# A change to a kernel

A Trainium2 kernel in raw Bass. Each change is traced through the code before it is run; then its result is given, and at the end why.

## The inputs

From the reference program:

~~~python
D_MODEL = 1024
BATCH = 1
SEQ = 512
DEPTH = 1
MIX_WIDTH = D_MODEL
POOL_WIDTH = D_MODEL // 4
POOL_WINDOWS = (2, 4, 8, 16)
POOL_GROUP = POOL_WIDTH // len(POOL_WINDOWS)
HEAD_DIM = 64
ATTN_WIDTH = MIX_WIDTH - POOL_WIDTH
N_HEADS = ATTN_WIDTH // HEAD_DIM
DILATED_CONFIGS = ((128, 1), (512, 4), (2048, 16))
BLOCK = 128
ROPE_THETA = 10000.0
IN_WIDTH = POOL_WIDTH + 3 * ATTN_WIDTH
_FF_RAW = -(-8 * D_MODEL // 3)
D_FF = ((_FF_RAW + 255) // 256) * 256
EPS = 1e-6
CHUNK = 64
Q_BLOCK = 128
H_DIFF = 4
H_FOX = 6
H_CHUNK = 6
N_PREV_CHUNKS = 8
REL_CLIP = 128
D_FF_2 = 2816
CONV_WIDTH = 3
PLE_DIM = 256
NEG_INF = -1e30
W_DIFF = H_DIFF * HEAD_DIM
W_FOX = H_FOX * HEAD_DIM
W_CHUNK = H_CHUNK * HEAD_DIM
MIX_WIDTH_2 = W_DIFF + W_FOX + W_CHUNK
IN_SIZES = (W_DIFF,) * 5 + (W_FOX,) * 3 + (H_FOX,) + (W_CHUNK,) * 3
IN_COLS = sum(IN_SIZES)
IN_SPLITS = tuple(int(c) for c in np.cumsum(IN_SIZES)[:-1])
_drawn_inputs = setup_inputs
def setup_inputs(seed=0):
    out = dict(first_inputs(seed))
    for name, value in second_inputs(seed + 1).items():
        if name != "x":
            out[name + "_2"] = value
    return out
def setup_inputs(seed=0):
    import zlib
    import numpy as np
    out = dict(_drawn_inputs(seed))
    spreads = {}
    factors = {'qk_gain_2': 3.888,
     'lam_params_2': 8.0,
     'subln_gain_2': 5.3,
     'rel_bias_2': 8.0,
     'conv_b_2': 6.306,
     'ln_ple_2': 38.568,
     'ln_ffn_2': 3.699}
    for name, (base, spread) in spreads.items():
        noise = np.random.default_rng([zlib.crc32(name.encode()), seed]).standard_normal(out[name].shape)
        drawn = base * np.exp(spread * noise) if base else spread * noise
        out[name] = __import__('jax').numpy.asarray(drawn.astype(out[name].dtype))
    for name, factor in factors.items():
        out[name] = (out[name] * factor).astype(out[name].dtype)
    return out
~~~

## The kernel

This version passes the check below. Parts that the changes do not touch are left out, as marked.

~~~python
from contextlib import ExitStack
import numpy as np
import concourse.bass as bass
from concourse import mybir
P = 128
S = 512
T = S // P
D = 1024
KB = D // P
FF = 2816
MT = FF // P
HD = 64
# ... lines 13 to 37 left out
POOL_PARTS = 4
# ... lines 39 to 56 left out
def norm_steps(b):
    if b == 0:
        return [("pre", 0), ("pre", 1), ("hook", 0), ("turned", 0), ("pre", 2), ("turned", 1), ("pre", 3), ("turned", 2),
                ("turned", 3)]
    first = [("post", 0), ("post", 1), ("pre", 0), ("pre", 1), ("hook", 0)]
    if b == 4:
        return first + [("post", 2), ("turned", 0), ("post", 3), ("pre", 2), ("turned", 1), ("pre", 3), ("turned", 2),
                        ("hook", 1), ("turned", 3)]
    return first + [("turned", 0), ("turned", 1), ("post", 2), ("post", 3), ("hook", 1), ("pre", 2), ("pre", 3),
                    ("turned", 2), ("turned", 3)]
# ... lines 67 to 90 left out
SHIFTS = [{"act": {"S": 0.6, "T": -0.12, "out_rows": -1.8, "split": -0.42, "values": -0.12},
           "all": {"N": -0.12, "PV": 1.24, "T": -0.12, "mean": 1.5},
           "dve": {"out_rows": -0.88, "split_rest": -0.3},
           "pool": {"N": 0.6, "mean": -2.42, "pool_d": -0.9, "split_lo": -1.2}},
          {"act": {"S": 0.12, "exp": 0.72, "od_square": 0.9, "out_rows": 0.3},
           "all": {"PV": -1.0, "values": 0.18},
           "dve": {"N": -0.78, "turn": 0.42},
           "pool": {"N": -0.6, "zeros": -5.6}}]
class Slots:
    RANK = {kind: i for i, kind in enumerate((
        "split", "exp", "proj", "poolproj", "values", "square", "early rows", "zeros", "N", "N2", "mix",
        "split_lo", "out", "mixT", "T", "T2", "early sum", "S", "E", "PV", "PVd", "decay", "poolmix",
        "od_square", "combine", "table", "mask", "widen", "mean", "pool_d", "decay_ln", "decay_log", "decay_abs", "lam_sum",
        "lam_exp", "lam", "sum", "rows", "turn", "split_rest", "out_rows"))}
# ... lines 105 to 109 left out
    def add(self, n, *steps):
        self.at.setdefault(n, []).extend(steps)
    def in_order(self):
        self.pos = {}
        for n in sorted(self.at):
            for i, s in enumerate(self.at[n]):
                self.pos[s] = n + 0.02 * self.rank(s) + 1e-5 * i
        return sorted(self.pos, key=self.pos.get)
def mixer_plan(chunks, units, diff_maps, tables, outs, late):
    b = int(diff_maps > 0)
    slots, first = Slots({k for k, chunk in enumerate(chunks) if chunk[0] == "d"}), {}
    n = loads = 0
    def low_parts(load, n, shared):
        for i, later in enumerate((0, 0) if shared else ((0, 1, 2, 2), (0, 0, 0, 1))[b]):
            slots.add(n + later, ("split_lo", load, i))
        if shared:
            slots.add(n + 1, ("split_rest", load, 1))
    for k, chunk in enumerate(chunks):
        first[k] = n
        if k == 0 and diff_maps:
            for i, tile in enumerate(FIRST_TILES):
# ... lines 131 to 138 left out
        for half in range(1 if chunk[0] == "pool" else 2):
            loads += 1
            for i in range(2):
                slots.add(n + i + 0, ("split", loads, i))
            low_parts(loads, n, diff_maps and loads >= 12)
            for t in range(2 * POOL_PARTS if chunk[0] == "pool" else T):
                slots.add(n, ("poolproj", k, t // POOL_PARTS, t % POOL_PARTS) if chunk[0] == "pool" else ("proj", k, half, t))
                n += 1
    end = n
    slots.add(6, ("zeros",))
    ready = {}
    if not diff_maps:
        slots.add(first[2], ("lam_sum",))
        slots.add(first[2] + 2, ("lam_exp",))
        slots.add(first[2] + 4, ("lam",))
    for k, chunk in enumerate(chunks):
        kind = chunk[0]
        if kind == "pool":
            n = first[k] + POOL_PARTS
            for m in range(2):
                for step in [("widen", m, j) for j in range(2 + 2 * m)] + [("mean", m, 0), ("mean", m, 1), ("pool_d", m)]:
                    slots.add(n, step)
                    n += 1
                slots.add(n + 2, ("poolmix", m))
            continue
        normed = kind in ("d", "fox", "chk")
        for t in range(T):
            n = first[k] + T + t
            if kind in ("qkv", "fox", "chk"):
                slots.add(n + 0, ("values", k, t))
            if normed:
                slots.add(n, ("square", k, t))
                slots.add(n + 0, ("sum", k, t))
            slots.add(n + {"d": 2, "fox": 1, "chk": 1}.get(kind, 0), ("rows", k, t))
        if chunk == ("fox", 0):
            slots.add(n + 2, ("decay_abs",))
            slots.add(n + 3, ("decay_ln",), ("decay_log",))
            slots.add(n + 5, ("decay",))
        if kind in ATTENDED:
            queries = n + {"d": 3, "fox": 2, "chk": 2}.get(kind, (2, 1)[b])
            keys = queries + (kind == "d")
            slots.add(queries, ("turn", k, 0))
            slots.add(keys, ("turn", k, 1))
            ready[maps_of(chunk)[0] // 2] = keys + (4 if chunk == ("fox", 0) else 2)
    at = -1
    for n, (m, t) in enumerate(units):
        at = max(at + 1, ready[m // 2])
        slots.add(at, ("S", m, t))
        for step in tables.get(n, ()):
            slots.add(at + 1, step)
        if m >= diff_maps:
            slots.add(at + 1, ("N", m, t))
            slots.add(at + 4, ("T", m, t))
            slots.add(at + 4, ("E", m, t))
            if t == 0:
                slots.add(at + 0 + (6 if diff_maps or m == units[-1][0] else 7 if m == units[-1][0] - 4 else 5), ("PV", m))
        else:
            slots.add(at + 1, ("exp", m, t))
        if m < diff_maps and m % 2:
            slots.add(at + 1, ("N2", m // 2, t))
            slots.add(at + 2, ("mix", m // 2, t))
            slots.add(at + (4, 5)[b], ("T2", m // 2, t))
            if t == 0 and m % 4 == 3:
                n = max(at + 5, end + 1) + m // 4
                slots.add(n, ("PVd", m // 4), ("od_square", m // 4), ("combine", m // 4))
                slots.add(n + (5, 2)[m // 4], ("mixT", m // 4))
    for j in range(2):
        for k in range(RB):
            slots.add(first[8 + j] + 4 + 2 * k if diff_maps else end - 4 + 2 * j + k, ("out_rows", j, k))
        slots.add(end, ("split", loads + 1, j))
        if diff_maps:
            slots.add(end, ("split_lo", loads + 1, j))
        else:
            slots.add(end + 1 + j, ("split_rest", loads + 1, j))
    if diff_maps:
        slots.add(end, ("split_rest", loads + 1, 1))
    for i, n in enumerate(outs):
        slots.add(end + n, ("out", i // 2, i % 2))
    steps = slots.in_order()
    pos = slots.pos
    for i, (step, mark) in enumerate(late):
        pos[step] = pos[mark] - 1e-3 + 1e-6 * i if mark in pos else 1e6 + i
# ... lines 221 to 229 stand in the diff
    units = sum([units_of(c) for c in chunks if c[0] in ATTENDED], [])
    late = [(("out", 0, 2), ("poolmix", 1)), (("out", 0, 3), None), (("out", 1, 2), None), (("out", 1, 3), None)]
    return chunks, units, mixer_plan(chunks, units, 0, {}, (0, 2, 4, 6), late)
def block2_plan():
    chunks = [("fox", i) for i in range(3)] + [("chk", i) for i in range(3)] + [("d", h) for h in range(4)] + [("dv",)]
    units = sum([units_of(c) for c in chunks if c[0] in ATTENDED], [])
    tables = {}
    for i in range(2, 10):
        n = units.index((12 + i if i < 8 else 2 * (i - 8) + 1, 0))
        tables.setdefault(n, []).append(("table", i))
        if i < 6:
            tables.setdefault(n + 2, []).append(("mask", i))
    late = [(("out", 0, 2), ("mixT", 1)), (("out", 1, 2), ("mixT", 1)), (("out", 0, 3), None), (("out", 1, 3), None)]
    return chunks, units, mixer_plan(chunks, units, 8, tables, (1, 3, 4, 6), late)
class Counts:
    def __init__(self, steps, base):
        self.of, self.n = {}, dict(base)
        for s in steps:
            self.of[s] = dict(self.n)
            kind = s[0]
            if kind in ("proj", "out") or kind == "poolproj" and s[3] == POOL_PARTS - 1:
                self.n["product"] += 1
            if kind == "rows" or kind == "poolproj" and s[3] == POOL_PARTS - 1:
                self.n["bank"] += 1
            if kind in ("turn", "PV", "PVd", "mixT", "decay", "poolmix"):
                self.n["shared"] += 1
            if kind in ("turn", "S", "sum", "E", "N", "N2", "mix", "PV", "out_rows"):
                self.n[kind] += 1
            if kind in ("T", "T2"):
                self.n["turned"] += 1
# ... lines 260 to 267 stand in the diff
    N_OUT, N_DOWN, N_UP = D // (RB * P), MT // RB, 2 * (MT // 2)
    N_ROWS = N_OUT - 2
    C_OUT1 = 2 * PAIRS + 1
    C_UP1 = C_OUT1 + N_OUT
    C_DOWN1 = C_UP1 + 4
    C_MIX2 = C_DOWN1 + N_DOWN
    C_OUT2 = C_MIX2 + 2 * len(chunks2)
    C_UP2 = C_OUT2 + N_OUT
    C_DOWN2 = C_UP2 + 2 * WHOLE
    C_PP = C_DOWN2 + N_DOWN
    C_GATE = C_PP + 1
    C_END = C_GATE + GATE_LOADS
    G_OUT1 = n1.n["product"] - 2 * T
    G_UP1 = G_OUT1 + T * N_OUT
    G_DOWN1 = G_UP1 + 8
    G_MIX2 = G_DOWN1 + T * N_DOWN
    n2 = Counts(steps2, {**n1.n, "product": G_MIX2})
    G_OUT2 = n2.n["product"] - 2 * T
    G_UP2 = G_OUT2 + T * N_OUT
    G_DOWN2 = G_UP2 + 4 * WHOLE
    G_PP = G_DOWN2 + T * N_DOWN
    G_GATE = G_PP + T
    class Mixer:
        pass
    mixers = []
    for b, (cnt, steps, chunks, units, c0, norm) in enumerate(((n1, steps1, chunks1, units1, 0, 0),
                                                               (n2, steps2, chunks2, units2, C_MIX2, 2))):
        m = Mixer()
        m.b, m.cnt, m.steps, m.chunks, m.c0, m.norm = b, cnt, steps, chunks, c0, norm
        m.c_out = (C_OUT1, C_OUT2)[b]
        m.orders = (orders1, orders2)[b]
        m.g_out = cnt.n["product"] - 2 * T
        m.unit = {s[1:]: cnt.of[s]["S"] for s in steps if s[0] == "S"}
        m.chunk_of_map = {map_: k for k, c in enumerate(chunks) if c[0] in ATTENDED for map_ in maps_of(c)}
        m.loads, m.load_at, m.consumed, m.bank_free, m.work_free, m.ring_at = [], {}, [], {}, {}, {}
        bank_free, work_free = {}, 0
        for k, chunk in enumerate(chunks):
            for half in range(1 if chunk[0] == "pool" else 2):
                m.load_at[k, half] = len(m.loads)
                m.loads.append((k, KH * half, KB if chunk[0] == "pool" else KH))
                last = ("poolproj", k, 1, POOL_PARTS - 1) if chunk[0] == "pool" else ("proj", k, half, T - 1)
                m.consumed.append(cnt.of[last]["product"] + 1)
            for t in range(2 if chunk[0] == "pool" else T):
                m.bank_free[k, t] = bank_free.get(t)
                bank_free[t] = cnt.of[("poolproj", k, t, POOL_PARTS - 1) if chunk[0] == "pool" else ("rows", k, t)]["bank"] + 1
            m.work_free[k] = work_free
            if chunk[0] in ATTENDED:
                work_free = cnt.of["turn", k, 1]["shared"] + 1
                m.ring_at[k] = len(m.ring_at)
        m.bank_end = bank_free
        m.values_hi = {}
        for s in steps:
            if s[0] == "values":
                m.values_hi[s[1:]] = len(m.values_hi) + 1 + 24 * b
        m.buffer_free, turned = {}, {}
        for s in steps:
            if s[0] == "T":
                turned[m.unit[s[1:]]] = cnt.of[s]["turned"] + 1
            if s[0] == "T2":
                turned[m.unit[2 * s[1] + 1, s[2]]] = cnt.of[s]["turned"] + 1
        for key, u in m.unit.items():
            m.buffer_free[key] = turned.get(u - NPROB)
        m.mixed_free = {m.unit[2 * s[1], s[2]] + NPROB: cnt.of[s]["mix"] + 1 for s in steps if s[0] == "mix"}
        m.pt_set, m.pt_free, users = {}, {}, []
        for map_, t in units:
            diff = b == 1 and map_ < 8
            if t == T - 1 and not diff:
                m.pt_set[map_] = len(users) % 2
# ... lines 336 to 352 stand in the diff
    for m in mixers:
        for n, (k, kb0, kbs) in enumerate(m.loads):
            dmas[m.c0 + n] = len(columns(m.chunks[k]))
    def raw_count(c):
        return 16 * sum(dmas[c % 2:c + 1:2])
    def more_dmas(b, slot):
        first = (C_UP1, C_UP2)[b]
        c = first + (slot - first) % 2
        return raw_count(c) - (8 * c + 16 - 8 * (c % 2))
    def turn_of(mx, k, key):
        base = 6 * (mx.ring_at[k] % 2) + key
        return P * key, (base, base + 3), {"qkv": 0, "d": 0, "fox": 2, "chk": 4}[mx.chunks[k][0]] + key
    def tile_of_map(mx, m):
        return 6 * (mx.ring_at[mx.chunk_of_map[m]] % 2) + 3 * (m % 2)
    def ring_free(mx, k):
        earlier = [j for j, at_ in mx.ring_at.items() if at_ == mx.ring_at[k] - 2]
        return mx.unit[maps_of(mx.chunks[earlier[0]])[1], 0] + 1 if earlier else 0
    def value_pair(mx, k):
        return {"qkv": 0, "fox": 0, "chk": 3}[mx.chunks[k][0]] + mx.chunks[k][1]
    def pair_map(mx, pair):
        return 8 * mx.b + 2 * pair
    def table_of_map(m):
        return 6 + m // 2 if m < 8 else None if m < 14 else m - 14
    def mix_place(mx, m):
        return 2 + (m - 8 * mx.b) // 2, HD * (m % 2)
    def sum_column(h, t):
        return 2 * T * (h // 2) + 2 * t + h % 2
    def td_blocks(t):
        first = (9, 7, 4, 0)[t]
        return slice(first, first + t + 1)
    with ExitStack() as ctx:
        def sb(name, shape, dt=F32):
            return ctx.enter_context(nc.sbuf_tensor(name, shape, dt))
        def sem(name):
            return ctx.enter_context(nc.semaphore(name))
        x = sb("x", [P, T, D])
        h_hi = sb("h_hi", [P, KB, S], F32R)
        h_lo = sb("h_lo", [P, KB, S], F32R)
        w_raw = sb("w_raw", [P, 2, CHUNK])
        w_hi = sb("w_hi", [P, 2, CHUNK], F32R)
        w_lo = sb("w_lo", [P, 2, CHUNK], F32R)
        ident = sb("ident", [P, P])
        nid = sb("nid", [P, 6], F32R)
        y_ss = sb("y_ss", [P, 2 * T])
        y_rs = sb("y_rs", [P, 2 * T])
        x_ss = sb("x_ss", [P, 5 * T])
        x_rs = sb("x_rs", [P, 5 * T])
        den = sb("den", [P, 8])
        neg_max = sb("neg_max", [P, 8])
        rden = sb("rden", [P, 8])
        qk_ss = sb("qk_ss", [P, 4, 4])
        qk_rs = sb("qk_rs", [P, 4, 4])
        half_neg = sb("half_neg", [P, 2 * T])
        gcol = sb("gcol", [P, 8])
        lam = sb("lam", [P, 8])
        den_c = sb("den_c", [P, 2 * T])
        rs_c = sb("rs_c", [P, 2 * T])
        den_d = sb("den_d", [P, 4 * T])
        gate_bias = sb("gate_bias", [P, 6])
        pool_inv = sb("pool_inv", [P, 2, 16])
        pool_gain = sb("pool_gain", [P, 2])
        decay = sb("decay", [P, 2, T, 6])
        arena_kib = 108
        sb("spare", [P, 97])
        sb("arena", [P, int(arena_kib * KIB) // 4])
        arena_start = nc.sbuf_base - int(arena_kib * KIB)
        ps = ctx.enter_context(nc.psum_tensor("ps", [P, 8, 512], F32))
        def at(name, kib, shape, dt=F32):
            assert kib * KIB + int(np.prod(shape[1:])) * 4 <= arena_kib * KIB, name
            return nc.alloc_sbuf_tensor_at(name, shape, dt, offset=arena_start + int(kib * KIB))
        hid = at("hid", 0, [P, MT, S])
        st_hi = at("st_hi", 44, [P, 2, RB, S], F32R)
        st_lo = at("st_lo", 52, [P, 2, RB, S], F32R)
        y_scaled = at("y_scaled", 60, [P, 2, D])
        h_tok = at("h_tok", 68, [P, 2, D])
        junk = at("junk", 76, [P, D])
        act_gate = at("act_gate", 80, [P, 2, S])
        act_val = at("act_val", 84, [P, 2, S])
        p_tok = at("p_tok", 88, [P, T, 256])
        pT = at("pT", 92, [P, RB, S])
# ... lines 433 to 440 left out
        w_sum = [at(f"w_sum{i}", kib, [P, KH, P]) for i, kib in enumerate((56, 58, 104, 106))]
        p1, p35, p5 = (at(name, kib, [P, 2, HALF]) for name, kib in (("p1", 88), ("p35", 90), ("p5", 92)))
        t_sums = [at(f"t_sum{i}", 20 + 4 * i, [P, KH, HALF]) for i in range(4)]
        t_hi = [at(f"t_hi{i}", kib, [P, KH, HALF], F32R) for i, kib in enumerate((60, 68, 76))]
        t_lo = [at(f"t_lo{i}", kib, [P, KH, HALF], F32R) for i, kib in enumerate((64, 72, 84))]
        t3_lo = at("t3_lo", 88, [P, KH, HALF], F32R)
        t4_hi = at("t4_hi", 98.5, [P, KH, HALF], F32R)
        t4_lo = [at(f"t4_lo{i}", kib, [P, KH // 2, HALF], F32R) for i, kib in enumerate((96, 106))]
# ... lines 449 to 451 left out
        mixT = at("mixT", 0, [P, KB, S])
        work = at("work", 16, [P, T, CW])
        vs = at("vs", 20, [P, 3, T, 2, P], F32R)
        out_hi = [[at(f"out_hi{b}{j}", kib, [P, RB, S], F32R) for j, kib in enumerate(((24, 58), (24, 20))[b])] for b in range(2)]
        out_lo = [[at(f"out_lo{b}{j}", kib, [P, RB, S], F32R) for j, kib in enumerate(((66, 62), (28, 36))[b])] for b in range(2)]
# ... lines 457 to 459 left out
        pt_hi = at("pt_hi", 82, [P, 2, 13, P], F32R)
        pt_lo = at("pt_lo", 95, [P, 2, 13, P], F32R)
# ... lines 462 to 515 left out
        biased = sem("biased")
# ... lines 517 to 591 left out
        def gate_pieces(j, t):
            return [(i, at_, wide, G_GATE + T * j + t + (1 if at_ == 0 else 2))
                    for i, (c, t2, at_, wide) in enumerate(GATE_PIECES) if j == 2 * c + 1 and t == t2]
# ... lines 595 to 685 left out
        def _(sp):
# ... lines 687 to 707 left out
            def out_chunks(w, c0, b):
                for j, c in enumerate(OUT_ORDER[b]):
                    load(c0 + j, (c0 + j) % 2, rows(w)[c], rows=True)
            def mixed_pairs(w, c0):
# ... lines 712 to 721 left out
                with sp.Fori(1, N_MIXED) as q:
                    for half, (sem_, value) in enumerate(((gate_w_sums, 4 * q), (gate_w_lo, gate_pieces_done(q - 1, 2)))):
# ... lines 724 to 728 left out
            def blocks(gate, up):
                for i in range(2):
                    for e, w in enumerate((gate, up)):
                        load(C_UP1 + 2 * i + e, (C_UP1 + e) % 2, cols(w, CW * i))
                for e, w in enumerate((gate, up)):
                    sp.wait_ge(lo_done, 4 * (C_UP1 + e + 3))
                    sp.dma_start(by_cols((C_UP1 + e) % 2)[0], cols(w, 2 * CW)).then_inc(raw_block[e], 16)
                with sp.Fori(1, N_BLOCK // 2) as i:
                    for e, w in enumerate((gate, up)):
# ... lines 738 to 789 left out
            for i, (c, t, at_, wide) in enumerate(GATE_PIECES):
# ... lines 791 to 795 left out
        def _(pool):
# ... lines 797 to 833 left out
            def mixer(mx):
                own_n, own_d = mx.cnt.of[mx.steps[0]]["N"], 0
                for s in mx.orders["pool"]:
# ... lines 837 to 844 left out
                    elif kind == "combine":
# ... lines 846 to 854 left out
                    elif kind == "N2":
                        h, t = s[1:]
                        u, col = mx.unit[2 * h, t], sum_column(h, t)
# ... lines 858 to 861 left out
                    elif kind == "N":
                        u, kn = mx.unit[s[1:]], P * (s[2] + 1)
# ... lines 864 to 867 left out
                    elif kind == "table":
                        i = s[1]
                        last = max(mx.unit[m, 0] for m in range(20) if table_of_map(m) == i - 2)
                        pool.wait_ge(biased, last + 1)
# ... lines 872 to 956 left out
            pool.wait_ge(shared_filled, n1.n["shared"])
# ... lines 958 to 981 left out
            pool.wait_ge(shared_filled, n2.n["shared"])
# ... lines 983 to 996 left out
        def _(act):
# ... lines 998 to 1021 left out
            def norm(b, post, g_y, hooks):
                for kind, t in norm_steps(b):
# ... lines 1024 to 1036 left out
                    elif kind == "turned":
# ... lines 1038 to 1041 left out
            def values_hi(mx, k, t):
                act.wait_ge(products_done, mx.cnt.of["proj", k, 1, t]["product"] + 1)
                if value_pair(mx, k) >= 3:
                    earlier = pair_map(mx, value_pair(mx, k) - 3) + 1
                    act.wait_ge(shared_filled, mx.cnt.of["PV", earlier]["shared"] + 1)
                act.activation(values(mx, k, t)[0], value_columns(t), ACT.Copy).then_inc(v_hi_done, 1)
            def mixer(mx):
                of_block[0] = mx.b
                for s in mx.orders["act"]:
# ... lines 1051 to 1061 left out
                    elif kind == "turn":
# ... lines 1063 to 1066 left out
                        act.wait_ge(shared_filled, of["shared"] + 1)
# ... lines 1068 to 1071 left out
                        if j == 0:
                            act.wait_ge(turn_hi_done, 2 * (of["turn"] + 1))
# ... lines 1074 to 1077 left out
                    elif kind == "exp" or kind == "S" and not (mx.b and s[1] < 8):
                        u, kn = mx.unit[s[1:]], P * (s[2] + 1)
# ... lines 1080 to 1084 left out
                        act.wait_ge(biased, u + 1)
                        act.activation(p, p, ACT.Exp, bias=neg_max[:, u % 8:u % 8 + 1], scale=-1.0,
                                       accum_out=total).then_inc(exp_done, 1)
                    elif kind == "T":
                        m, t = s[1], s[2]
                        act.wait_ge(prob_turned, of["turned"] + 1)
                        if t == T - 1 and mx.pt_free[m]:
                            act.wait_ge(shared_filled, mx.pt_free[m])
                        act.activation(pt_hi[:, mx.pt_set[m], t:4 * t + 1:3, :],
                                       ps[:, mx.bank[s], 0:P * (t + 1)].rearrange("p (j n) -> p j n", n=P), ACT.Copy)\
                            .then_inc(pt_hi_done, 1)
                    elif kind == "T2":
                        h, t = s[1], s[2]
                        act.wait_ge(prob_turned, of["turned"] + 1)
# ... lines 1099 to 1103 left out
                    elif kind == "PV":
                        act.wait_ge(shared_filled, of["shared"] + 1)
                        act.activation(tmp[0:HD, :], ps[HD:P, mx.bank[s], :], ACT.Copy).then_inc(pv_low_done, 1)
                    elif kind == "out_rows":
                        j, k, c = s[1], s[2], OUT_ORDER[mx.b][s[1]]
                        if k == 0:
                            act.wait_ge(scores_done, mx.unit[(9, 13)[mx.b], 0] + 1)
                            act.wait_ge(shared_filled, mx.cnt.of["PV", pair_map(mx, (3, 5)[mx.b]) + 1]["shared"] + 1)
                            act.wait_ge(shared_read, mx.cnt.of["PV", pair_map(mx, 2 * c - 1) + 1]["shared"] + 1)
                        act.activation(out_hi[mx.b][j][:, k, :], mixT[:, RB * c + k, :], ACT.Copy).then_inc(out_hi_done, 1)
                    elif kind == "od_square":
                        act.wait_ge(shared_filled, mx.cnt.of["PVd", s[1]]["shared"] + 1)
                        act.activation(tmp[:, :], ps[:, mx.bank["PVd", s[1]], :], ACT.Square, scale=0.125)\
# ... lines 1117 to 1120 left out
                    elif kind == "decay_abs":
                        act.wait_ge(decay_in, 1)
                        act.activation(decay[:, 1, :, :], decay[:, 1, :, :], ACT.Exp).then_inc(decay_exp, 1)
                    elif kind == "decay_ln":
                        act.wait_ge(decay_sum, 1)
                        act.activation(decay[:, 1, :, :], decay[:, 1, :, :], ACT.Ln).then_inc(decay_ln, 1)
                    elif kind == "decay":
                        act.wait_ge(ft_zeroed, 1)
                        act.wait_ge(shared_filled, of["shared"] + 1)
# ... lines 1130 to 1166 left out
            def block_swiglu():
# ... lines 1168 to 1220 left out
                def period(p, e, last=False):
# ... lines 1222 to 1226 left out
                    if last:
# ... lines 1228 to 1233 left out
                    if last:
# ... lines 1235 to 1245 left out
                    if last:
# ... lines 1247 to 1254 left out
                    if last:
# ... lines 1256 to 1262 left out
                    if not last:
# ... lines 1264 to 1269 left out
                period(N_BLOCK - 2, 0, last=True)
                act.wait_ge(part_done, parts_done(N_BLOCK - 1, 3))
            def conv_swiglu(c0, g0, hid0):
# ... lines 1273 to 1322 left out
                def mixed_pair(q, e, first=False, last=False):
                    i = q + WHOLE
                    if last:
# ... lines 1326 to 1356 left out
                    if last:
# ... lines 1358 to 1367 left out
                    if not last:
# ... lines 1369 to 1394 left out
                mixed_pair(q, 1, last=True)
# ... lines 1396 to 1407 left out
            row_products((mixT, 0), N_OUT, C_OUT1, G_OUT1,
                         [(shared_read, n1.of["poolmix", 1]["shared"] + 1)], start=2, used=mixers[0].first_rows,
                         last_ready=[(shared_read, n1.n["shared"])])
# ... lines 1411 to 1415 left out
            row_products((mixT, 1), N_OUT, C_OUT2, G_OUT2,
                         [(shared_read, n2.of["PV", 19]["shared"] + 1)], start=2, used=mixers[1].first_rows,
                         last_ready=[(shared_read, n2.n["shared"])])
# ... lines 1419 to 1440 left out
        def _(dve):
# ... lines 1442 to 1450 left out
            def norm(b, post, g_y, hooks, between=None):
                for kind, t in norm_steps(b):
# ... lines 1453 to 1482 left out
                    elif kind == "turned":
# ... lines 1484 to 1508 left out
            def rows_of_projection(mx, s):
# ... lines 1510 to 1533 left out
                else:
                    r = mx.cnt.of["sum", k, t]["sum"]
                    if mx.chunks[k] == ("fox", 0):
                        dve.tensor_tensor(decay[:, 0, t, :], bank[:, 384:390], gate_bias[:, :], ALU.add)
# ... lines 1538 to 1546 left out
            def lower_parts(mx, s, of):
                key, bank = s[2], mx.bank[s]
                col, tiles, g = turn_of(mx, s[1], key)
                dve.wait_ge(zeros_set, mx.b + 1)
                for i, tile in enumerate(tiles):
                    rows, others = head_rows(i)
                    dve.wait_ge(turn_hi_done, 2 * of["turn"] + i + 1)
                    low = ring[others, tile, :] if key else ring[rows, tile + 2, :]
# ... lines 1555 to 1558 left out
            z_gate, e_gate = decay[:, 0, :, :], decay[:, 1, :, :]
            def decay_abs(mx):
                gates = max(mx.cnt.of[s]["bank"] for s in mx.steps if s[0] == "rows" and mx.chunks[s[1]] == ("fox", 0))
# ... lines 1562 to 1564 left out
            def combine(mx, pair):
                bank = ps[:, mx.bank["PVd", pair], :].rearrange("p (n d) -> p n d", d=HD)
# ... lines 1567 to 1575 left out
            def biased_scores(mx, m, t):
                u, kn = mx.unit[m, t], P * (t + 1)
# ... lines 1578 to 1591 left out
                if mx.buffer_free.get((m, t)):
                    dve.wait_ge(prob_turned, mx.buffer_free[m, t])
                dve.tensor_tensor_reduce(out=prob[:, u % NPROB, 0:kn], in0=ps[:, mx.bank["S", m, t], 0:kn], in1=table, scale=-1.0,
                                         scalar=BIG, op0=ALU.add, op1=ALU.min, accum_out=neg_max[:, u % 8:u % 8 + 1])\
                    .then_inc(biased, 1)
            def mixer(mx):
                for s in mx.orders["dve"]:
# ... lines 1599 to 1606 left out
                    elif kind == "poolmix":
                        dve.wait_ge(shared_filled, of["shared"] + 1)
                        dve.tensor_scalar(mixT[:, s[1], :], ps[:, mx.bank[s], :], pool_gain[:, s[1]:s[1] + 1], None, ALU.mult)\
                            .then_inc(shared_read, 1)
                    elif kind == "mixT":
                        dve.wait_ge(shared_filled, of["shared"] + 1)
                        dve.tensor_scalar(mixT[:, s[1], :], ps[:, mx.bank[s], :], gcol[:, 6:7], None, ALU.mult)\
                            .then_inc(shared_read, 1)
                    elif kind == "turn":
                        lower_parts(mx, s, of)
                    elif kind == "out_rows":
                        j, k, c = s[1], s[2], OUT_ORDER[mx.b][s[1]]
                        dve.wait_ge(out_hi_done, 4 * mx.b + 2 * j + k + 1)
                        dve.tensor_tensor(out_lo[mx.b][j][:, k, :], mixT[:, RB * c + k, :],
# ... lines 1621 to 1647 left out
                    elif kind == "decay":
# ... lines 1649 to 1651 left out
                    elif kind == "combine":
                        combine(mx, s[1])
                    elif kind == "S":
                        biased_scores(mx, s[1], s[2])
                    elif kind == "N":
                        u = mx.unit[s[1:]]
                        dve.wait_ge(exp_done, u + 1)
                        dve.reciprocal(rden[:, u % 8:u % 8 + 1], den[:, u % 8:u % 8 + 1]).then_inc(rden_done, 1)
                    elif kind == "N2":
                        u = mx.unit[2 * s[1], s[2]]
                        dve.wait_ge(exp_done, u + 2)
                        dve.reciprocal(rden[:, u % 8:u % 8 + 1], den[:, u % 8 + 1:u % 8 + 2]).then_inc(second_rden, 1)
                    elif kind == "mix":
                        u, kn = mx.unit[2 * s[1], s[2]], P * (s[2] + 1)
# ... lines 1666 to 1669 left out
                    elif kind == "E":
                        m, t = s[1:]
                        bank, blocks = mx.bank["T", m, t], slice(t, 4 * t + 1, 3)
                        dve.wait_ge(pt_hi_done, mx.cnt.of["T", m, t]["turned"] + 1)
                        dve.tensor_tensor(pt_lo[:, mx.pt_set[m], blocks, :],
                                          ps[:, bank, 0:P * (t + 1)].rearrange("p (j n) -> p j n", n=P),
                                          pt_hi[:, mx.pt_set[m], blocks, :].bitcast(F32), ALU.subtract)\
                            .then_inc(pt_lo_done, 1)
                    elif kind == "PV":
                        kb, low = mix_place(mx, s[1])
                        dve.wait_ge(pv_low_done, of["PV"] + 1)
                        dve.tensor_tensor(mixT[low:low + HD, kb, :], ps[0:HD, mx.bank[s], :], tmp[0:HD, :], ALU.add)\
# ... lines 1682 to 1705 left out
            def block_swiglu(st0):
# ... lines 1707 to 1733 left out
                def begin():
# ... lines 1735 to 1747 left out
                    for n, name in enumerate(("S1", "A11", "A12", "S4")):
                        lo(name, 0, n + 1)
                    for n, name in enumerate(("A22", "S2")):
# ... lines 1751 to 1766 left out
                def period(p, e, last=False, first=False):
# ... lines 1768 to 1773 left out
                    if last:
# ... lines 1775 to 1781 left out
                    if last:
# ... lines 1783 to 1787 left out
                    lo("S3", 1 - e, round_done(p + 2, 2 if last else 4))
# ... lines 1789 to 1796 left out
                    if last:
# ... lines 1798 to 1804 left out
                    if not last:
# ... lines 1806 to 1829 left out
                period(N_BLOCK - 2, 0, last=True)
# ... lines 1831 to 1840 left out
            def conv_swiglu(c0, g0, st0):
# ... lines 1842 to 1869 left out
                def turned_lo(n):
                    dve.wait_ge(t_hi_done2, n)
                    if n == 4:
                        for i, low in enumerate(t4_lo):
# ... lines 1874 to 1893 left out
                def whole_pair(i):
# ... lines 1895 to 1909 left out
                    else:
                        for n, name in enumerate(("A11", "S1", "A12", "S4")):
# ... lines 1912 to 1925 left out
                def mixed_pair(q, e, first=False, last=False):
                    i = q + WHOLE
                    if last:
# ... lines 1929 to 1948 left out
                    if last:
                        for quarter in range(4):
                            split_lo(C_DOWN2, C_DOWN2 % 2, quarter)
                    else:
                        for n, name in enumerate(("A11", "S1", "A12")):
# ... lines 1954 to 1964 left out
                mixed_pair(N_MIXED - 1, 1, last=True)
# ... lines 1966 to 1974 left out
            dve.wait_ge(shared_read, n1.n["shared"])
            dve.wait_ge(lo_done, 4 * (C_OUT1 + 2))
            row_products((mixT, 0), N_OUT, C_OUT1, G_OUT1, 0, start=2)
# ... lines 1978 to 1983 left out
            dve.wait_ge(shared_read, n2.n["shared"])
            dve.wait_ge(lo_done, 4 * (C_OUT2 + 2))
            row_products((mixT, 1), N_OUT, C_OUT2, G_OUT2, N_ROWS + N_DOWN, start=2)
# ... lines 1987 to 2007 left out
        def _(pe):
            def products(out_, pairs, first=True, last=True):
                for n, (s_hi, s_lo, m_hi, m_lo) in enumerate(pairs):
                    pe.matmul(out_, s_hi, m_hi, start=first and n == 0, stop=False, skip_group_check=True)
                    pe.matmul(out_, s_hi, m_lo, start=False, stop=False, skip_group_check=True)
                    mm = pe.matmul(out_, s_lo, m_hi, start=False, stop=last and n == len(pairs) - 1,
                                   skip_group_check=True)
                return mm
            def turn(b, t):
# ... lines 2017 to 2021 left out
            def turn_ahead(b, t):
                for t2 in ((), (2,), (3,), ())[t]:
                    turn(b, t2)
# ... lines 2025 to 2036 left out
            def by_semaphore(name):
                return {"biased": biased, "pt_lo": pt_lo_done, "pt_hi": pt_hi_done, "shared": shared_read}[name]
# ... lines 2039 to 2057 left out
            def mixer(mx):
                for s in mx.orders["pe"]:
                    kind, of = s[0], mx.cnt.of[s]
                    if kind == "proj":
                        k, half, t = s[1:]
                        n = mx.load_at[k, half]
                        if (k, half, t, mx.b) == (0, 0, 0, 0):
                            turn(0, 0)
                            turn(0, 1)
                        if k == 0 and mx.b == 1 and (half, t) in ((1, 1), (0, 2)):
                            turn(mx.norm, 3 - half)
# ... lines 2069 to 2090 left out
                    elif kind == "poolproj":
# ... lines 2092 to 2099 left out
                        mm = products(ps[:, m, :], [(hi[:, i, col], lo[:, i, col], h_hi[:, i, :], h_lo[:, i, :])
                                                    for i in range(per * part, per * part + per)],
                                      first=part == 0, last=part == POOL_PARTS - 1)
                        if part == POOL_PARTS - 1:
                            mm.then_inc(products_done, 1)
                    elif kind == "out":
# ... lines 2106 to 2108 left out
                        def ready(k, half):
# ... lines 2110 to 2113 left out
                            elif j == 0 and k == 0:
                                name, count = mx.bank_last[2 * t + half]
# ... lines 2116 to 2118 left out
                    elif kind == "turn":
# ... lines 2120 to 2126 left out
                    elif kind == "mixT":
                        pe.wait_ge(shared_read, mx.cnt.of["PVd", s[1]]["shared"] + 1)
# ... lines 2129 to 2132 left out
                    elif kind == "poolmix":
# ... lines 2134 to 2137 left out
                    elif kind == "decay":
# ... lines 2139 to 2141 left out
                        for t in range(T):
                            for j in range(t + 1):
                                mm = pe.matmul(ps[0:6, bank, P * t:P * t + P], decay[:, 0, j, :],
# ... lines 2145 to 2147 left out
                    elif kind == "S":
# ... lines 2149 to 2151 left out
                        if t == T - 1:
                            pe.wait_ge(shared_read, mx.cnt.of["turn", k, 1]["shared"] + 1)
                            pe.wait_ge(queries_copied, mx.cnt.of["turn", k, 0]["queries"] + 1)
                            if fox:
                                pe.wait_ge(shared_read, mx.cnt.of["decay",]["shared"] + 1)
# ... lines 2157 to 2163 left out
                    elif kind in ("T", "T2"):
                        if kind == "T":
                            u = mx.unit[s[1:]]
                            pe.wait_ge(normed, mx.cnt.of[("N",) + s[1:]]["N"] + 1)
                        else:
                            u = mx.unit[2 * s[1] + 1, s[2]]
# ... lines 2170 to 2174 left out
                    elif kind == "PV":
# ... lines 2176 to 2178 left out
                        pe.wait_ge(pt_lo_done, mx.cnt.of["E", m, 0]["E"] + 1)
                        bank = own_bank(mx, s)
                        for j in range(T):
                            v, later, blocks = vs[:, (pair + 1) % 3, j, hh, :], slice(P * j, S), slice(4 * j, 3 * j + 4)
                            pe.matmul(ps[:, bank, later], v, pt_hi[:, mx.pt_set[m], blocks, :], start=j == 0, stop=False,
                                      skip_group_check=True)
                            mm = pe.matmul(ps[:, bank, later], v, pt_lo[:, mx.pt_set[m], blocks, :], start=False,
                                           stop=j == T - 1, skip_group_check=True)
                        mm.then_inc(shared_filled, 1)
                    elif kind == "PVd":
                        pe.wait_ge(bank_read, mx.cnt.of["rows", mx.chunks.index(("dv",)), T - 1]["bank"] + 1)
                        pe.wait_ge(pt_hi_done, mx.cnt.of["T2", 2 * s[1] + 1, 0]["turned"] + 1)
# ... lines 2191 to 2199 left out
            def row_tile(t, rows_hi, rows_lo, slot, first, last, ready=None, by_halves=False):
                _, hi, lo = by_rows(slot)
                tok = slice(P * t, P * t + P)
                for n in range(2 * RB):
# ... lines 2204 to 2212 left out
                    mm = pe.matmul(bank, rows_lo[:, k, tok], hi[:, k, col], start=False,
                                   stop=last and k == RB - 1, skip_group_check=True)
                return mm
            def row_products(n, c0, st0, b, start=0, order=range(T), bank_waits={}, between={}):
                def chunk(j, jslot, first=False):
# ... lines 2218 to 2220 left out
                    for t in (order if first else range(T)):
                        if first:
                            if t in between:
                                between[t]()
                            for s, v in bank_waits.get(t, ()):
# ... lines 2226 to 2231 left out
                for late, t in LAST_TILES:
# ... lines 2233 to 2238 left out
                    if late and t >= 2:
                        turn(b, t - 2)
                    row_tile(t, st_hi[:, j % 2], st_lo[:, j % 2], (c0 + j) % 2, False, late == 1, ready)\
                        .then_inc(products_done, 1)
            def up_products(c0, b, gate_read, gate0, hid0, small_turns=None):
                def of_half(which, m, half):
                    _, hi, lo = by_cols((c0 + which) % 2)
                    tok, col = slice(256 * half, 256 * half + 256), slice(P * m, P * m + P)
                    for q in range(4):
                        if m == 0 and half == 0:
                            pe.wait_ge(lo_done, 4 * (c0 + which) + q + 1)
                        mm = products(ps[:, 2 * which + m, tok],
                                      [(hi[:, k, col], lo[:, k, col], h_hi[:, k, tok], h_lo[:, k, tok])
                                       for k in (2 * q, 2 * q + 1)], first=q == 0, last=q == 3)
# ... lines 2253 to 2263 left out
                for which in range(2):
                    for m in range(2):
                        of_half(which, m, 0)
                        if which == 1 and m == 0:
                            turn(b, 2)
                            turn(b, 3)
# ... lines 2270 to 2277 left out
            def part(bank, name, e, rows_hi, rows_lo, first, count, weights=None):
                pe.wait_ge(piece_lo, count)
                hi, lo = weights or (piece(w_hi, name, e), piece(w_lo, name, e))
                products(bank, [(hi[:, k, :], lo[:, k, :], rows_hi[:, k, :], rows_lo[:, k, :]) for k in range(KH)],
                         first=first, last=True).then_inc(part_done, 1)
# ... lines 2283 to 2321 left out
            def gate_part_of(name, e, bank, rows_hi, rows_lo, first, count):
# ... lines 2323 to 2325 left out
                products(gate_acc(bank, e), [(hi[:, k, :], lo[:, k, :], rows_hi[:, k, :], low[k]) for k in range(KH)],
                         first=first, last=True).then_inc(gate_part, 1)
            def mixed_pair(q, e, first=False, last=False):
# ... lines 2329 to 2353 left out
                for half in range(2):
                    mm = products(ps[:, 3, :], [(hi[:, k, P:CW], lo[:, k, P:CW], h_hi[:, k, :], h_lo[:, k, :])
                                                for k in range(KH * half, KH * half + KH)], first=half == 0, last=half == 1)
                    if half:
                        mm.then_inc(val_part, 1)
                    if half == (0 if last else 1):
# ... lines 2360 to 2363 left out
            def mixed_products():
# ... lines 2365 to 2368 left out
                mixed_pair(N_MIXED - 1, 1, last=True)
# ... lines 2370 to 2406 left out
            for j in range(GATE_LOADS):
                c, half = divmod(j, 2)
                _, hi, lo = gate_weights((C_GATE + j) % 2)
                for t in range(T):
# ... lines 2411 to 2415 left out
                    for i, at_, wide, _ in pieces:
# ... lines 2417 to 2419 left out
                        mm = products(gate_bank(c, t, at_, wide),
                                      [(h_hi[:, KH * half + k, tok], h_lo[:, KH * half + k, tok], hi[:, k, col], lo[:, k, col])
                                       for k in range(KH)], first=half == 0, last=half == 1)
                        if half or i == pieces[-1][0]:
                            mm.then_inc(products_done, 1)
_INS = ['x', 'ln_pre_mix', 'w_in', 'w_pool', 'pool_scale', 'w_out', 'ln_post_mix', 'ln_pre_ffn', 'w_gate',
# ... lines 2426 to 2450 left out
def kernel(**inputs):
# ... lines 2452 to 2454 left out
    given = {name: np.ascontiguousarray(inputs[name]) for name in _INS}
    dist = np.arange(P)[:, None] - (np.arange(S)[None, :] - (S - P))
    rel = np.asarray(inputs["rel_bias_2"])[0]
    given["rel_table"] = np.ascontiguousarray(rel[:, np.clip(dist, -P, P) + P].transpose(1, 0, 2))
    given.update(_constants())
    arrays, A = {}, {}
    for name, a in given.items():
# ... lines 2462 to 2467 left out
~~~

## The check

Each version is built for the chip and then run in the instruction-level simulator with its race detector on. The run must end, and the outputs must be finite and agree with the reference within bounds. A version can fail by a data race, a semaphore race, a deadlock, NaN or inf, wrong values, a read of memory that it has not written, or a refusal by the build. The simulator fills memory that was never written with NaN and refuses most reads of bytes that still belong to an earlier tile.

## Change 1, to the kernel above

~~~diff
--- before.py
+++ after.py
@@ -221,9 +221,10 @@
     for s in pos:
         pos[s] += SHIFTS[b].get("all", {}).get(s[0], 0)
     steps = sorted(pos, key=pos.get)
-    orders = {e: sorted(pos, key=lambda s: pos[s] + SHIFTS[b].get(e, {}).get(s[0], 0)) for e in ("act", "dve", "pool")}
+    when = {e: {s: pos[s] + SHIFTS[b].get(e, {}).get(s[0], 0) for s in pos} for e in ("act", "dve", "pool")}
+    orders = {e: sorted(pos, key=when[e].get) for e in when}
     orders["pe"] = steps
-    return steps, orders
+    return steps, orders, when
 def block1_plan():
     chunks = [("qkv", p) for p in range(PAIRS)]
     chunks.append(("pool",))
@@ -260,8 +261,8 @@
             if kind == "turn" and s[2] == 0:
                 self.n["queries"] += 1
 def two_blocks_kernel(nc, A, out):
-    chunks1, units1, (steps1, orders1) = block1_plan()
-    chunks2, units2, (steps2, orders2) = block2_plan()
+    chunks1, units1, (steps1, orders1, when1) = block1_plan()
+    chunks2, units2, (steps2, orders2, when2) = block2_plan()
     counted = dict.fromkeys(("product", "bank", "shared", "turned", "turn", "queries", "S", "sum", "E", "N", "N2", "mix", "PV",
                              "combine", "out_rows"), 0)
     n1 = Counts(steps1, counted)
@@ -336,17 +337,19 @@
                 m.pt_free[map_] = users[-2] if len(users) >= 2 else None
                 users.append(cnt.of["PV", map_]["shared"] + 1)
         m.plain_users = users
-        takers = [s for s in steps if s[0] in ("S", "T", "T2", "turn", "PV", "PVd", "mixT", "decay", "poolmix")]
-        m.bank, m.returned, given = {}, {}, []
+        when = (when1, when2)[b]
+        m.bank, m.returned, given, free_at = {}, {}, dict.fromkeys(range(4, 8)), dict.fromkeys(range(4, 8), -1.0)
         for s in steps:
             if s[0] in ("S", "T", "T2", "turn", "PV", "PVd", "mixT", "decay", "poolmix"):
-                m.bank[s] = 4 + (len(given) - len(takers)) % 4
-                m.returned[s] = given[-4] if len(given) >= 4 else None
-                given.append(("biased", m.unit[s[1:]] + 1) if s[0] == "S" else
-                             ("pt_lo", cnt.of[("E",) + s[1:]]["E"] + 1) if s[0] == "T" else
-                             ("pt_hi", cnt.of[s]["turned"] + 1) if s[0] == "T2" else
-                             ("shared", cnt.of[s]["shared"] + 1))
-        m.bank_last = {m.bank[s]: given[n] for n, s in enumerate(takers)}
+                bank = min(free_at, key=free_at.get)
+                m.bank[s], m.returned[s] = bank, given[bank]
+                given[bank] = (("biased", m.unit[s[1:]] + 1) if s[0] == "S" else
+                               ("pt_lo", cnt.of[("E",) + s[1:]]["E"] + 1) if s[0] == "T" else
+                               ("pt_hi", cnt.of[s]["turned"] + 1) if s[0] == "T2" else
+                               ("shared", cnt.of[s]["shared"] + 1))
+                last = ("E",) + s[1:] if s[0] == "T" else ("combine", s[1]) if s[0] == "PVd" else s
+                free_at[bank] = when["act" if s[0] == "T2" else "dve"][last]
+        m.bank_last = given
         m.first_rows = cnt.of["out", 0, T - 1]["product"] + 1 - m.g_out
         mixers.append(m)
     dmas = [1] * C_END
~~~

### Trace

1. The diff, in order.
 - `mixer_plan` keeps each engine's sort key in `when[e][s]`; `orders` sorts by it, and `when` is returned too.
 - The callers unpack `when1` and `when2`.
 - In the mixer set-up, the PSUM bank (4 to 7) of each taker (S, T, T2, turn, PV, PVd, mixT, decay, poolmix) is no longer `4 + (len(given) - len(takers)) % 4`. It is now `min(free_at, key=free_at.get)`.
 - `m.returned[s]` becomes the last release mark of that bank, and `m.bank_last` becomes the final marks.
 - No buffer, shape or semaphore is added.

2. Are `orders` unchanged? The sort key is the same expression, sorted over the same `pos`, and the sort is stable. `orders["pe"] = steps` is kept. `when` is built before that line, so it holds only act, dve and pool. `when["dve"][last]` exists for `("E",m,t)` and `("combine",p)`, because all three dictionaries are keyed by every step of `pos`. This closes.

3. Are the release marks right? The `(name, count)` tuples are unchanged. A T bank is released by E through `pt_lo`, and E itself waits on `pt_hi_done`, so the ScalarE read is over as well. Each `returned[s]` names the previous taker of that same bank, so no bank is handed on without its mark. The first four takers get None, as before.

4. Can a taker wait on a release that lies too far ahead? The four banks act as a heap: pop the smallest free time, push the new one. Before taker n, at least one of takers 0..n-4 is still in the heap, so the popped time is at most the largest free time among those. In block 1 the free times follow the take times closely. S, turn, PV and poolmix have no dve shift there, so they free at their own position; T frees at its E, 0.20 later. The marks waited for are therefore close to the old ones, and no cycle shows among the takers themselves.

5. Did the old rotation protect something else? ScalarE's PV writes `tmp[0:HD, :]` after only `shared_filled`, while VectorE's previous PV reads `tmp`. Successive PVs in block 1 are at least two slots apart. Around map 7, PV(7) at A+4.62 is popped by S at A+6.34, before PV(8) at A+6.62. The order survives there.

6. Who else uses banks 4 to 7? The `out` products do: for `j == 0 and k == 0` they read `name, count = mx.bank_last[2 * t + half]`. Tile t = 2 thus uses banks 4 and 5, and t = 3 uses banks 6 and 7. In block 1 `late` has `(("out", 0, 2), ("poolmix", 1))`, and `pos[step] = pos[mark] - 1e-3 + ...` puts `out(0,2)` just ahead of `poolmix(1)` in PE order. The old formula ended on bank 7 for the last taker, since (-1) % 4 = 3. Question: which bank does `poolmix(1)` get now?

7. Block 1 positions.
 - Chunk k (k = 0..5) starts at 8k. `queries = keys = 8k + 9` and `ready = 8k + 11`, so 48 units fill slots 11 to 58 without gaps.
 - Offsets within a slot, from 0.02 × rank plus the `all` shift: T .28-.12 = .16, S .34, E .36, poolmix .44, PV .38+1.24 = 1.62, turn .76.
 - S is in slots 11 to 58, and T in slots 15 to 62.
 - Turns come in pairs at slots 9, 17, 25, 33, 41, 49.
 - `units_of` is not printed. One map after another is the order that fits `tmp`: interleaved PVs would be only three takers apart, which the old four-taker rotation would not have ordered.
 - On that order, (m,0) is at 14+4m and PV at 20.62+4m, that is slots 20, 24, ..., 44 for maps 0 to 6. Map 7 has offset 7 and lands at 50.62; maps 8, 9 and 10 at 52, 56, 60; map 11 (offset 6) at 65.62.
 - The pool chunk starts at 48. `poolmix(0)` is at 57+2 = 59.44 and `poolmix(1)` at 64+2 = 66.44.
 - `poolmix(1)` is the last taker.

8. The heap by hand, written as banks sorted by free time. A single taker rotates: [a,b,c,d] → [b,c,d,a]. In a slot with T then S, T takes a and S takes b. S frees at .34, before E at .36, giving [c,d,b,a]. Four such pairs restore the list.
 - Start [4,5,6,7]. Two turns give [6,7,4,5]; S 11 to 14 leave it.
 - 15: [4,5,7,6]; 16: [7,6,5,4]; 17 with turns: [6,7,5,4].
 - 18: [5,4,7,6]; 19: [7,6,4,5]; 20 with PV: [5,6,7,4].
 - 21 to 24 with PV: [6,7,4,5]; 25 with turns: [7,6,4,5].
 - 26: [4,5,6,7]; 27: [6,7,5,4]; 28 with PV: [4,7,6,5].
 - 29 to 32 with PV: [7,6,5,4]; 33 with turns: [6,7,5,4].
 - 34: [5,4,7,6]; 35: [7,6,4,5]; 36 with PV: [5,6,7,4].
 - 37 to 40 with PV: [6,7,4,5]; 41 with turns: [7,6,4,5].
 - 42, 43, 44 with PV: [4,7,6,5]; 45 to 48: the same.
 - 49: [6,5,7,4], turns: [7,4,6,5]; 50: [6,5,4,7], PV: [5,4,7,6].
 - 51: [7,6,4,5]; 52 with PV: [5,6,7,4]; 53 to 56 with PV: [6,7,4,5].
 - 57: [4,5,7,6]; 58: [7,6,5,4].

9. The tail. T 59 takes 7 and `poolmix(0)` takes 6: [5,4,7,6]. T 60 takes 5 and PV(10) takes 4: [7,6,5,4]. T 61 takes 7, T 62 takes 6: [5,4,7,6]. PV(11) at 65.62 takes 5: [4,7,6,5]. `poolmix(1)` at 66.44 takes bank 4.

10. Consequence. `m.bank_last[4]` is now `("shared", cnt.of["poolmix",1]["shared"] + 1)`. PE reaches `out(0,2)` at 66.439 and, for t = 2 and half 0, waits for `shared_read` to reach that count. The last of those increments is VectorE's for `poolmix(1)`, which first does `dve.wait_ge(shared_filled, of["shared"] + 1)`. That fill comes from PE's own `poolmix(1)`, which is queued after `out(0,2)`. The Trainium skill's architecture page says that each engine has its own instruction stream and that engines synchronize only through semaphores. PE therefore cannot pass its own wait, and the cycle closes. The wait lines inside `ready` (2110 to 2118) are only partly printed; the `bank_last` lookup is.

11. Block 2 has the same exposure: `out(0,2)` and `out(1,2)` stand before `mixT(1)`, which the old formula put on bank 7 and the new one leaves unpinned. Its bank need not be worked out, because block 1 stops first.

12. Weighing. The greedy choice is sound among the takers but drops the property that the last taker lands outside banks 4 and 5. By the hand count `poolmix(1)` gets bank 4, so PE waits for a release of a product it has not yet issued, on every schedule. The forecast is a deadlock in block 1's mixer. The remaining doubt lies in the unprinted unit order and the length of the hand count.

Verdict before the run: it deadlocks (chance of passing: 9 in 100).

### Result

The version deadlocked.

~~~text
DeadlockException: Deadlock detected!
simulate(): machine quiescent with 31 timeline(s) still parked — deadlock:
  core 0 I-1997: parked on SemWait { wait: SyncWait { sync_type: semaphore, id: 144, ant_name: Some("shared_read"), wait_mode: sem_ge_imm, wait_value: Some(26), wait_reg: None }, receive_overhead_ns: 8 }
  core 0 I-201: parked on SemWait { wait: SyncWait { sync_type: semaphore, id: 123, ant_name: Some("lo_done"), wait_mode: sem_ge_imm, wait_value: Some(64), wait_reg: None }, receive_overhead_ns: 0 }
  core 0 I-4518: parked on SemWait { wait: SyncWait { sync_type: semaphore, id: 143, ant_name: Some("shared_filled"), wait_mode: sem_ge_imm, wait_value: Some(26), wait_reg: None }, receive_overhead_ns: 7 }
  core 0 I-831: parked on SemWait { wait: SyncWait { sync_type: semaphore, id: 143, ant_name: Some("shared_filled"), wait_mode: sem_ge_imm, wait_value: Some(26), wait_reg: None }, receive_overhead_ns: 8 }
  core 0 I-8344: parked on SemWait { wait: SyncWait { sync_type: semaphore, id: 144, ant_name: Some("shared_read"), wait_mode: sem_ge_imm, wait_value: Some(26), wait_reg: None }, receive_overhead_ns: 29 }
[cut]
~~~

## Trying a fix

Steps 9 and 10 found this fault; step 11 names block 2's exposure. Block 1 has 12 turn, 12 PV and 2 poolmix fills, so `poolmix(1)` is number 26: the `shared_read` wait in I-1997 and the `shared_filled` wait in I-4518 match. Takers after `("out", 0, 2)` must avoid banks 4 and 5.

~~~diff
--- before.py
+++ after.py
@@ -341,4 +341,6 @@
         m.bank, m.returned, given, free_at = {}, {}, dict.fromkeys(range(4, 8)), dict.fromkeys(range(4, 8), -1.0)
         for s in steps:
+            if s == ("out", 0, 2):
+                free_at = {bank: free_at[bank] for bank in (6, 7)}
             if s[0] in ("S", "T", "T2", "turn", "PV", "PVd", "mixT", "decay", "poolmix"):
                 bank = min(free_at, key=free_at.get)
~~~

Once `out(0,2)` is reached, only banks 6 and 7 are offered, so `bank_last[4]` and `bank_last[5]` name earlier takers in both blocks. `poolmix(1)` should take bank 7 and still wait for that bank's mark. The greedy choice stays everywhere else. The risk is an ordering in the left-out lines of block 2, such as a reused `tmp` or statistics column, that leaned on the old rotation; the printed `PV` wait on `E` covers most of the `tmp` cases. Chance of passing: 77 in 100.

The patched version passed the check.

The run confirms that block 1 and block 2 complete with correct values once banks 4 and 5 are withdrawn at `out(0,2)`; it was not run on a chip. The patch cures the fault. It gives up the greedy choice among four banks only for takers after that tile: `poolmix(1)` in block 1 and, by the printed offsets, `mixT(1)` in block 2. That `poolmix(1)` takes bank 7 rests on the hand count.

## Why change 1 failed

The rule is that an engine must not wait for a release that depends on a step later in its own stream. It comes from the code's waits and the Trainium skill's statement that each engine has its own instruction stream. Before the change, `4 + (-1) % 4` put the last taker on bank 7, outside the out tile's banks. A chip would hang as well (not run); the skill's debugging page names unsatisfiable semaphore waits as a cause of hangs.

The trace in hindsight. The forecast was right. Step 10 decided it, on the bank that steps 7 to 9 counted out. The recount of the heap again ends at [4,7,6,5] before `poolmix(1)`, which takes bank 4. Step 7 guessed the order inside the unprinted `units_of`, and step 10 rested partly on the hidden lines of `ready`. The messages name no engine. Two of them wait for `shared_read` at 26, and ScalarE's first `row_products` call is given the same count, so I-1997 by itself does not single out PE's wait. The pass of the patched version, which only withdraws banks 4 and 5 at `out(0,2)`, indicates that `poolmix(1)` had held one of the two. It does not tell which, nor confirm the unit order. Step 11's exposure in block 2 stays unshown, because the failing version stopped in block 1; the patched version's restriction covers block 2 as well.

To carry over. When a fixed rotation of banks becomes a greedy choice, check each consumer that reads a bank's final release mark: every step of the waiting engine on which that mark depends must come before the consumer in that engine's own order.
